# A change to a kernel

A Trainium2 kernel in raw Bass. Each change is traced through the code before it is run; then its result is given, and at the end why.

## The inputs

From the reference program:

~~~python
D_MODEL = 1024
BATCH = 1
SEQ = 256
DEPTH = 1
HEAD_DIM = 64
GRID_W = 64
NA_HEADS = 8
NA_KH_MAX = 8
NA_KW = 16
NA_QCB = NA_KW
NA_SPAN = 2 * NA_KW
SW_HEADS = 8
SW_KV_HEADS = 2
SW_WINDOW = 128
SW_BLOCK = 128
T5_BUCKETS = 32
T5_MAX_DIST = 128
FFN_HIDDEN = -(-8 * D_MODEL // (3 * 256)) * 256
A_W = NA_HEADS * HEAD_DIM
B_QW = SW_HEADS * HEAD_DIM
B_KVW = SW_KV_HEADS * HEAD_DIM
IN_WIDTHS = [A_W, A_W, A_W, B_QW, B_KVW, B_KVW, D_MODEL, D_MODEL]
IN_WIDTH = sum(IN_WIDTHS)
IN_SPLITS = list(np.cumsum(IN_WIDTHS)[:-1])
RMS_EPS = 1e-6
NEG_INF = -1e30
CHUNK = 64
MIX_WIDTH = D_MODEL
RET_WIDTH = MIX_WIDTH // 2
RWKV_WIDTH = MIX_WIDTH - RET_WIDTH
RET_HEADS = 4
RET_HEAD_DIM = RET_WIDTH // RET_HEADS
RWKV_HEAD_DIM = 64
RWKV_HEADS = RWKV_WIDTH // RWKV_HEAD_DIM
DECAY_LORA = 64
AAA_LORA = 64
GATE_LORA = 128
RWKV_COLS = 3 * RWKV_WIDTH + DECAY_LORA + AAA_LORA + GATE_LORA
IN_COLS = 4 * RET_WIDTH + RWKV_COLS
N_GROUPS = 4
EXPERTS_PER_GROUP = 8
TOP_K = 2
def setup_inputs(seed=0):
    out = dict(first_inputs(seed))
    for name, value in second_inputs(seed + 1).items():
        if name != "x":
            out[name + "_2"] = value
    return out
def setup_inputs(seed=0):
    import zlib
    import numpy as np
    out = dict(_drawn_inputs(seed))
    spreads = {}
    factors = {'q_norm_a': 3.502,
     'k_norm_a': 3.23,
     'q_norm_b': 4.144,
     'k_norm_b': 4.974,
     'sink_b': 6.514,
     't5_table': 3.097,
     'ret_gn_gain_2': 3.738,
     'rwkv_k_k_2': 3.939,
     'rwkv_gn_gain_2': 7.001,
     'norm2_gain_2': 2.877,
     'b_route_group_2': 8.0,
     'b_route_expert_2': 3.577,
     'final_norm_gain_2': 2.852}
    for name, (base, spread) in spreads.items():
        noise = np.random.default_rng([zlib.crc32(name.encode()), seed]).standard_normal(out[name].shape)
        drawn = base * np.exp(spread * noise) if base else spread * noise
        out[name] = __import__('jax').numpy.asarray(drawn.astype(out[name].dtype))
    for name, factor in factors.items():
        out[name] = (out[name] * factor).astype(out[name].dtype)
    return out
~~~

## The kernel

This version passes the check below. Parts that the changes do not touch are left out, as marked.

~~~python
from contextlib import ExitStack
import numpy as np
import concourse.bass as bass
from concourse import mybir
F32 = mybir.dt.float32
F32R = mybir.dt.float32r
I32 = mybir.dt.int32
ALU = mybir.AluOpType
ACT = mybir.ActivationFunctionType
AX = mybir.AxisListType.X
P = 128
T = 256
NT = T // P
D = 1024
# ... lines 15 to 17 left out
EPS = 1e-6
# ... lines 19 to 27 left out
RET_H, RET_D = 4, 128
# ... lines 29 to 33 left out
E = 32
EG = 4
CAP = 32
NG = E // EG
# ... lines 38 to 42 left out
QUAD = 2 * SLOT
NQ = 4
B0 = NSLOT * SLOT
def layout(*fields, base=0):
    at, out = base, {}
# ... lines 48 to 57 left out
LE = layout(("G", 256), ("Gw", 256), ("sg", 512), ("h", 512), ("GT", 256), ("gap", 256))
# ... lines 59 to 78 left out
ROWS = layout(("sink", 8), ("brt", 36), ("ret_gn", 512), ("rw_gn", 512))
def constants():
# ... lines 81 to 106 left out
    half = RET_D // 2
# ... lines 108 to 120 left out
def t5_one_hot():
    rel = np.arange(-(T - 1), T + 1)
    half, exact = 16, 8
# ... lines 124 to 275 left out
def build(nc, A, out):
# ... lines 277 to 284 left out
    MB = [b for b in range(8) if b not in last]
    MB += last
    with ExitStack() as ctx:
        def sb(name, shape, dt=F32):
            return ctx.enter_context(nc.sbuf_tensor(name, shape, dt))
        def sem(name):
            return ctx.enter_context(nc.semaphore(name))
# ... lines 292 to 301 left out
        xn = sb("xn", [P, NT, D])
# ... lines 303 to 311 left out
        st = sb("st", [P, 256])
        rt = sb("rt", [P, 1024])
        cnt = sb("cnt", [P, 2], I32)
        gain3 = sb("gain3", [P, DK])
        psum = ctx.enter_context(nc.psum_tensor("psum", [P, 8, 512], F32))
# ... lines 317 to 348 left out
        eps_col = st[:, 176:179]
# ... lines 350 to 383 left out
        S = [xn[:, c // 2, 512 + 256 * (c % 2):768 + 256 * (c % 2)].rearrange("p (i v) -> p i v", v=64) for c in range(NCH)]
        centred = piece(LM["gap"][0], P)
        PC = sb("PC", [P, 4, NCH])
        quad = [piece(QUAD * n, EG, 4 * 512) for n in range(NQ)]
        quad = [[q[:, j] for j in range(EG)] for q in quad]
# ... lines 389 to 395 left out
        GT = area(LE, "GT", NT, P, of=spent)
        sg, hh = (spent[:, LE[n][0]:LE[n][1]] for n in ("sg", "h"))
        hhT = area(LE, "sg", 4, P, of=spent)
        final_gain = rows[:, ROWS["ret_gn"][0]:ROWS["ret_gn"][0] + D]
        dd = featL[:, 4:8, :].rearrange("p a b -> p (a b)").rearrange("p (n c) -> p n c", n=2)
        SPLIT = {2: (featL[:, 4:8, :].rearrange("p a b -> p (a b)"), spent[:, LE["sg"][0]:LE["h"][1]]),
                 3: (final_gain, late[:], spent[:, LE["GT"][0]:LE["gap"][1]])}
        def held(at, j, lo):
            if at < NQ + 2:
                return quad[at][j][:, lo:lo + 512]
# ... lines 406 to 419 left out
        e2, gp, w1, w2 = (rt[:, 598 + 2 * n:600 + 2 * n] for n in range(4))
# ... lines 421 to 431 left out
        down0_filled = sem("down0_filled")
# ... lines 433 to 443 left out
        dve_step = sem("dve_step")
        act_step = sem("act_step")
        rms_ready = sem("rms_ready")
# ... lines 447 to 476 left out
        count_ready = sem("count_ready")
        quad_in = [[sem(f"quad_in{n}_{k}") for k in range(4)] for n in range(NQ + 1)]
        quad_in.append([sem("x_place_in")])
        quad_in.append({j: sem(f"split_place_in{j}") for j in SPLIT})
        pieces_read = sem("pieces_read")
        onehot_ready = sem("onehot_ready")
        shares_ready = sem("shares_ready")
        at_copied = sem("at_copied")
        u_first = sem("u_first")
        y_first = sem("y_first")
        centre_ready = sem("centre_ready")
        merge_ready = sem("merge_ready")
        oh1_ready = sem("oh1_ready")
        gathered = sem("gathered")
        xg_ready = sem("xg_ready")
        silu_ready = sem("silu_ready")
# ... lines 493 to 499 stand in the diff
        d1_ready = sem("d1_ready")
        scattered = sem("scattered")
        shifted = sem("shifted")
        factor_ready = sem("factor_ready")
        out_ready = sem("out_ready")
        out_done = sem("out_done")
        rpb = A["rpb"]
        RPB = rpb.shape[1]
        rpb_copies = nc.dram_tensor("rpb_copies", (8, GRID_W, RPB), F32, kind="Internal").ap()
# ... lines 509 to 512 left out
        def unit(name, *parts):
            uname[name] = len(units)
            units.append(parts)
# ... lines 516 to 520 left out
        unit(("br", 0), (0, 4, D, kxn(A["w_branch_a"], 0, D)))
        unit(("br", 1), (0, 4, D, kxn(A["w_branch_b"], 0, D)))
# ... lines 523 to 527 left out
        for u in range(-(-FFK // 4)):
            kn = min(4, FFK - 4 * u)
            unit(("down", u), (0, kn, D, A["w_down"][512 * u:512 * u + kn * P, :].rearrange("(k p) n -> p k n", p=P)))
# ... lines 531 to 538 left out
        for n, parts in enumerate(units):
            loads_so_far[n % NSLOT] += 16 * len(parts)
            unit_level.append(loads_so_far[n % NSLOT])
# ... lines 542 to 556 left out
        last_fill[("down", 5)] = ("down", 1, 1)
# ... lines 558 to 563 left out
        def chunk(name, c, view, hi, last):
            chunk_of[name, c] = len(chunks)
            chunks.append((name, view, hi))
            chunk_last.append(last)
# ... lines 568 to 588 left out
        for n in range(FFK // 2):
            chunk(("down", n // 2), n % 2, lambda of, n=n: wview(("down", n // 2), 0, of)[:, 2 * (n % 2):2 * (n % 2) + 2, :],
                  ring[(FFK + n) % 4],
                  ("down", 1, 1) if n == FFK // 2 - 1 else None)
# ... lines 593 to 601 left out
        before, taken = [], {}
        for g, (_, _, hi) in enumerate(chunks):
            before.append(taken.get(hi))
# ... lines 605 to 633 left out
        def bank(*key):
            return psum[:, index[key] % 8, :]
# ... lines 636 to 638 left out
            def link(self, ins):
                ins.then_inc(self.sem, 1)
                self.n += 1
                self.eng.wait_ge(self.sem, self.n)
# ... lines 643 to 649 left out
        moe_w = {"gate": A["w_gate_2"], "up": A["w_up_2"], "down": A["w_down_2"]}
        QUADS_PER_GROUP = 6
        ALLQ = NG * QUADS_PER_GROUP
        PLACES = (2, 3, 1, 0)
        ONCE = (2, 1, 2, 2)
        FIRST = [(*PLACES, NQ, NQ + 1)] * 2 + [(PLACES[0], NQ + 2, *PLACES[1:], NQ)] * 2
        def once(r, pair, q, j):
            return isinstance(r, int) and isinstance(pair, int) and pair * 12 + q < NQ + ONCE[j]
        def quad_place(r, pair, q, j):
            if not isinstance(r, int):
                return PLACES[q % NQ]
            if once(r, pair, q, j):
# ... lines 662 to 667 stand in the diff
            return [quad[at][j][:, 512 * n:512 * n + 512] for n in range(4)] if (at, j) in SPACED else [quad[at][j]]
        def quad_level(r, pair, q, j):
            more = 16 * (len(first_parts(quad_place(r, pair, q, j), j)) - 1)
            if not isinstance(r, int):
                less = 16 if q % NQ >= NQ - ONCE[j] else 0
                return r * (12 * 16) + pair * (3 * 16) + (q // NQ + 1) * 16 - less + more
            if once(r, pair, q, j):
                return 16 + more
            return pair * (3 * 16) + ((q - ONCE[j]) // NQ + 1) * 16 + more
# ... lines 677 to 681 left out
        def _(sp):
            for t in range(NT):
                nc.sync.dma_start(x[:, t, :], A["x"][t * P:(t + 1) * P, :]).then_inc(x_in[t], 16)
            for n, parts in enumerate(units):
                if n >= NSLOT:
                    old = names[n - NSLOT]
                    if old in last_fill:
                        wait_filled(sp, *last_fill[old])
                    else:
                        sp.wait_ge(down_read, 2 * old[1] + 2)
                if n == 0:
                    off, k, w, src = parts[0]
                    for h in range(2):
                        cols_ = slice(w // 2 * h, w // 2 * (h + 1))
                        nc.sync.dma_start(piece(off, k, w)[:, :, cols_], src[:, :, cols_]).then_inc((first_in, slot_in[0])[h], 16)
# ... lines 697 to 699 left out
            def load_quad(r, pair, q, read=None, pieces=range(4)):
                gp, q6 = q // QUADS_PER_GROUP, q % QUADS_PER_GROUP
                kind, half = ("gate", "up", "down")[q6 // 2], q6 % 2
                e0 = pair * (2 * EG) + gp * EG
                w = moe_w[kind][e0:e0 + EG] if isinstance(e0, int) else moe_w[kind][bass.ds(e0, EG)]
                w = w.rearrange("j (p k) n -> p j (k n)", p=P)
                for j in pieces:
                    assert not once(r, pair, q, j)
                    if once(r, pair, q - NQ, j):
                        sp.wait_ge(pieces_read, 4 * FIRST[j].index(quad_place(r, pair, q, j)) + (j + 1))
                    elif read is not None:
                        sp.wait_ge(pieces_read, read + (j + 1))
                    at = quad_place(r, pair, q, j)
                    nc.sync.dma_start(quad[at][j], w[:, j, 2048 * half:2048 * half + 2048]).then_inc(quad_in[at][j], 16)
            def first_load(at, j, *steps, lo=0, hi=4):
                q = FIRST[j].index(at)
                w = moe_w[("gate", "up", "down")[q // 2]][j].rearrange("(p k) n -> p (k n)", p=P)
                col = 2048 * (q % 2)
                for n, part in enumerate(first_parts(at, j)):
                    if lo <= n < hi:
                        if steps:
                            wait_filled(sp, *steps[n])
                        nc.sync.dma_start(part, w[:, col:col + part.shape[1]]).then_inc(quad_in[at][j], 16)
                    col += part.shape[1]
            def moe_stream(r, first):
                if first:
                    inv = lambda *names: [("inv", *name) for name in names]
                    wait_filled(sp, "ro", NT - 1)
                    first_load(2, 0, ("natl", "K", 1), ("natl", "V", 1), ("vraw", 1), *inv(("P2", 1)))
                    first_load(2, 1, *inv(("P2T", 1), ("X1", 1), ("P4", 1), ("P4T", 1)))
                    wait_emptied(sp, "mat", "Aak", 1)
                    first_load(NQ, 0, *inv(("T16T", 0), ("Z1", 0), ("Z1", 1), ("X4", 1)))
                    first_load(3, 3, ("mat", "Arb", 1), *inv(("Z2", 0), ("Z2", 1)), ("mT", 0, 0))
                    sp.wait_ge(mixed_ready, 1)
                    first_load(2, 2, ("Q", 0), ("Q", 1), ("gn", 0), ("gn", 1))
                    first_load(NQ, 1, *inv(("TT", 0), ("TT", 1)), ("WT", 0), ("WT", 1))
                    first_load(3, 2, ("mat", "Ark", 1), ("St", 1), ("U", 2, 1), ("mT", 1, 0))
                    sp.wait_ge(mixed_ready, NT)
                    wait_filled(sp, "U", NCH - 1, 1)
                    first_load(2, 3)
                    wait_filled(sp, "Y", 1, 1)
                    first_load(3, 0)
                    first_load(3, 1)
                    sp.wait_ge(mixed_ready, 2 * NT)
                    first_load(NQ, 2)
                    first_load(1, 2)
                    first_load(NQ + 2, 3, hi=2)
                    wait_filled(sp, "wo2", 0, 1)
# ... lines 748 to 750 left out
                    wait_filled(sp, "wo2", 1, 0)
                    first_load(1, 3)
                    first_load(0, 0)
                    wait_filled(sp, "wo2", 1, 1)
                    first_load(NQ + 2, 2)
                    first_load(NQ + 2, 3, lo=2)
                    first_load(0, 1)
                    first_load(0, 2)
                    wait_filled(sp, "logit", NT - 1)
                    first_load(NQ, 3)
                    sp.wait_ge(xn_ready, 2 * NT)
                    sp.wait_ge(scattered, 2 * NT)
                    first_load(NQ + 1, 0)
                    load_quad(0, 0, NQ + 1, pieces=(1,))
# ... lines 765 to 773 stand in the diff
                        load_quad(r, 0, q)
                    with sp.Fori(0, NG // 2 - 1) as pair:
                        for q in range(NQ, 12 + NQ):
                            load_quad(r, pair + q // 12, q % 12, r * (4 * ALLQ) + pair * 48 + 4 * (q - NQ))
                    for q in range(NQ, 12):
                        load_quad(r, NG // 2 - 1, q, r * (4 * ALLQ) + 4 * (ALLQ - 12 + q - NQ))
            moe_stream(0, True)
            sp.wait_ge(count_ready, 1)
            most = sp.value_load(cnt[0:1, 0:1], min_val=0, max_val=T)
            with sp.If(most > CAP):
                with sp.Fori(1, ROUNDS) as r:
                    with sp.If(most > r * CAP):
# ... lines 786 to 792 stand in the diff
        @block.gpsimd
        def _(pool):
            lo = COLS["norm3"][0]
            for a in range(8):
                nc.gpsimd.dma_start(gain3[16 * a:16 * a + 16, :],
                                    A["cols"][:, lo + a:lo + a + 1].rearrange("(b k) a -> b (k a)", k=DK),
                                    allow_slow_non_contiguous=True).then_inc(gain3_in, 16)
            pool.wait_ge(rpb_copied, 16)
            for h in range(8):
                for half in range(2):
                    src = bass.AP(tensor=rpb_copies.tensor, offset=h * GRID_W * RPB + (5 - half) * 31 + 15,
                                  ap=[[RPB - 1, GRID_W], [31, 6], [1, GRID_W]])
                    nc.gpsimd.dma_start(biasA[64 * half:64 * half + 64, h], src).then_inc(biasA_in, 16)
# ... lines 806 to 809 left out
            def link(ins):
                ins.then_inc(share_step, 1)
                steps[0] += 1
                pool.wait_ge(share_step, steps[0])
# ... lines 814 to 817 left out
            link(ptt(oh1, oh1, bc(w1, E), ALU.mult))
            link(ptt(oh2, oh2, bc(w2, E), ALU.mult))
            ptt(comb, oh1, oh2, ALU.add).then_inc(comb_ready, 1)
            pool.wait_ge(pieces_read, 8)
            nc.gpsimd.dma_start(final_gain, A["final_gain"].to_broadcast([P, D])).then_inc(gain_in, 16)
        @block.tensor
        def _(pe):
            begun = set()
            def begin(*key):
# ... lines 827 to 831 left out
                return psum[:, n % 8, :]
            def end(ins):
                ins.then_inc(filled, 1)
            mm, tr = nc.tensor.matmul, nc.tensor.transpose
            def mm_halves(o, lhs, rhs, start, stop):
                for r in (slice(0, 64), slice(64, 128)):
                    ins = mm(o[r], lhs[:, r], rhs, start=start, stop=stop, skip_group_check=True)
# ... lines 839 to 845 left out
            def norm_T():
                for t in range(NT):
                    for h in range(2):
                        transposes(("nt", 0, t, h), [xn[:, t, (4 * h + k) * P:(4 * h + k + 1) * P] for k in range(4)],
# ... lines 850 to 856 left out
            def spread(n):
                b = begin("rb", n)
                pe.wait_ge(diag_ready, n)
                end(mm(b[:, 0:T], con("ones"), diag.rearrange("p t q -> p (t q)"), start=True, stop=True))
            def mm3(o, lhs, rhs, start, stop):
                mm(o, lhs[0], rhs[0], start=start, stop=False, skip_group_check=True)
                mm(o, lhs[0], rhs[1], start=False, stop=False, skip_group_check=True)
                return mm(o, lhs[1], rhs[0], start=False, stop=stop, skip_group_check=True)
# ... lines 865 to 1033 left out
            for c in RW_ORDER:
# ... lines 1035 to 1040 left out
                if c == 0:
                    b = begin("ss")
                    pe.wait_ge(kk2_ready, 1)
                    for f in range(4):
                        ins = mm(b[32 * f:32 * f + 32, 0:T], con("same")[:, 0:P:4], kk2[:, f, :], start=True, stop=True,
                                 skip_group_check=True)
# ... lines 1047 to 1239 left out
            def u_state(banks, c):
# ... lines 1241 to 1243 left out
                for i in range(4):
                    for par in range(2):
                        r = head_rows(par)
                        ins = mm(banks[par][head_rows(c % 2), 64 * i:64 * i + 64], WT[r, i, CH * c:CH * c + CH], S[c][r, i, :],
                                 start=False, stop=True, skip_group_check=True)
# ... lines 1249 to 1325 left out
            ybank = {(t, n): psum[:, MB[2 * t + n], :] for t in range(NT) for n in range(2)}
            wait_emptied(pe, "logit", 1)
            def busy(n):
                for _ in range(n):
                    mm(psum[:, MB[4], 0:P], ident, ident, start=True, stop=True)
            for t in range(NT):
                for n in range(2):
                    ins = mm(ybank[t, n], ident, x[:, t, 512 * n:512 * n + 512], start=True, stop=False, skip_group_check=True)
                    ins.then_inc(scattered, 1)
            b = begin("rank")
            pe.wait_ge(route_ready, 1)
            mm_halves(b[:, 0:E], con("before"), selr[:, 0, :], True, True)
            mm_halves(b[:, E:2 * E], con("ones"), selr[:, 0, :], True, False)
            end(mm_halves(b[:, E:2 * E], con("before"), selr[:, 1, :], False, True))
            b = begin("count")
            for t in range(NT):
                ins = mm_halves(b[:, 0:E], con("ones"), selr[:, t, :], t == 0, t == NT - 1)
# ... lines 1343 to 1349 stand in the diff
                def expert_ready(q, j):
                    pe.wait_ge(quad_in[place(q, j)][j], quad_level(r, pair, q, j))
                def gather(step):
                    bank_, ks = GATHERS[step]
                    b = psum[:, MB[bank_], :].rearrange("p (k s) -> p k s", k=4)
                    for k in ks:
                        for t in range(NT):
                            ins = mm(b[:, k - ks[0], :], xn[:, t, k * P:(k + 1) * P],
                                     G[:, t].rearrange("p e s -> p (e s)"), start=t == 0, stop=t == NT - 1)
# ... lines 1359 to 1362 left out
                for m in range(2):
                    for half in range(2):
                        if m == 0 and half == 1:
                            if isinstance(n, int) and n == 0:
                                wait_emptied(pe, "count")
                            gather(2)
                        q = 6 * gp + 2 * m + half
                        for k in range(4):
                            if m == 0 and (half, k) in GATHERED_AT:
                                pe.wait_ge(xg_ready, 3 * n + GATHERED_AT.index((half, k)) + 1)
                            for j in range(EG):
                                if k == 0:
                                    expert_ready(q, j)
                                ins = mm(psum[32 * j:32 * j + 32, MB[4 + m], :], xg[:, 4 * half + k, 32 * j:32 * j + 32],
                                         held(place(q, j), j, 512 * k), start=half == 0 and k == 0,
                                         stop=half == 1 and k == 3, skip_group_check=True)
                                if k == 3:
                                    ins.then_inc(pieces_read, 1)
                pe.wait_ge(shares_ready, n + 1)
                b = psum[:, MB[6], 0:2 * P].rearrange("p (t q) -> p t q", t=NT)
# ... lines 1383 to 1386 left out
                b = psum[:, MB[7], :].rearrange("p (k s) -> p k s", k=4)
# ... lines 1388 to 1391 left out
                def down(q, j, k, half):
                    at_ = 1024 * (k % 2) + 512 * half
                    return mm(psum[32 * j:32 * j + 32, MB[4 + half], :], hhT[:, k, 32 * j:32 * j + 32],
                              held(place(q, j), j, at_), start=k == 0, stop=k == 3, skip_group_check=True)
                q = 6 * gp + 4
                for k in range(2):
                    for half in range(2):
                        for j in range(EG):
                            if k == 0 and half == 0:
                                expert_ready(q, j)
                            ins = down(q, j, k, half)
# ... lines 1403 to 1408 stand in the diff
                            if k == 2 and half == 0:
                                expert_ready(q, j)
                            ins = down(q, j, k, half)
                            if k == 3 and half == 1:
                                ins.then_inc(pieces_read, 1)
                    if half == 0:
                        ins.then_inc(down0_filled, 1)
                pe.wait_ge(gt_ready, n + 1)
                for half in range(2):
                    pe.wait_ge((d0_ready, d1_ready)[half], n + 1)
# ... lines 1419 to 1431 stand in the diff
            most = pe.value_load(cnt[0:1, 0:1], min_val=0, max_val=T)
            with pe.If(most > CAP):
                with pe.Fori(1, ROUNDS) as r:
                    with pe.If(most > r * CAP):
                        moe_round(r)
        @block.scalar
        def _(act):
            a = Steps(act, act_step)
            fn = nc.scalar.activation
            empty = lambda ins, *key: a.empty("act", ins, *key)
            def squares(n, ready):
                fn(warm[:], eps_col[:, 0:1], ACT.Sqrt)
                for t in range(NT):
                    ready(t)
                    s = st[:, 2 * n + t:2 * n + t + 1]
                    a.link(fn(xn[:, t, :], x[:, t, :], ACT.Square, accum_out=s))
                    fn(s, s, ACT.Sqrt, scale=1.0 / D, bias=eps_col[:, 0:1]).then_inc(rms_ready, 1)
            n_roots = [0]
            def root(lo, n, d, k):
                n_roots[0] += 1
                act.wait_ge(var_ready, n_roots[0])
                s = st[:, lo:lo + n]
                fn(s, s, ACT.Sqrt, scale=1.0 / d, bias=eps_col[:, k:k + 1]).then_inc(root_ready, 1)
            def high_part(g, *also):
# ... lines 1456 to 1465 left out
                fn(high, view, ACT.Copy).then_inc(hi_ready, 1)
            def high_resid(n, j):
                wait_emptied(act, "nt", n, j)
                low, high = (ffn_v, ffn_parts[0]) if n == 1 else (featL, featR)
                fn(high[:, 2 * j:2 * j + 2, :], low[:, 2 * j:2 * j + 2, :], ACT.Copy).then_inc(feat_hi, 1)
            def spread(n):
                wait_filled(act, "rb", n)
                empty(fn(inv_rows, bank("rb", n)[:, 0:T], ACT.Copy), "rb", n)
            def high_features():
                for t in range(NT):
                    for h in range(2):
                        wait_emptied(act, "nt", 0, t, h)
                        fn(featR[:, 4 * h:4 * h + 4, t * P:(t + 1) * P],
                           featL[:, 4 * h:4 * h + 4, t * P:(t + 1) * P], ACT.Copy).then_inc(feat_hi, 1)
# ... lines 1480 to 1498 left out
            def qk_moved(*names):
                for name in names:
                    nk = 2 if name == "kb" else 4
                    for t in range(NT):
                        wait_filled(act, "qkT", name, t)
                        empty(fn(dsts[name][:, :, t * P:(t + 1) * P],
                                 bank("qkT", name, t)[:, 0:nk * P].rearrange("p (k q) -> p k q", k=nk),
                                 ACT.Copy, scale=colp(name)), "qkT", name, t)
            act.wait_ge(ident_in, 32)
            for n in range(9):
# ... lines 1509 to 1516 left out
                empty(fn(nat[:, :, lo:lo + 256], bank("p1", u, c).rearrange("p (t n) -> p t n", t=NT), ACT.Copy), "p1", u, c)
                if n == 5:
                    wait_filled(act, "t5")
                    empty(fn(tb_sb, bank("t5")[:, 0:REL], ACT.Copy), "t5")
# ... lines 1521 to 1524 left out
            def high_moved(*key):
                h, t = key[1:] if key[0] == "oT" else (key[2], key[1])
                wait_filled(act, *key)
                fn(featR[:, 4 * h:4 * h + 4, t * P:(t + 1) * P],
                   bank(*key).rearrange("p (k q) -> p k q", k=4), ACT.Copy).then_inc(feat_hi, 1)
# ... lines 1530 to 1585 left out
            for u in range(FFK // 2):
# ... lines 1587 to 1591 left out
                fn(hT_parts[0][:, 2 * u:2 * u + 2, :], hTl[:, 2 * u:2 * u + 2, :], ACT.Copy).then_inc(hT_hi, 1)
# ... lines 1593 to 1597 left out
            squares(2, lambda t: wait_emptied(act, "down", t, 1))
            high_part(first["rw", 3] + 2)
            for n, c in enumerate(RW_ORDER):
# ... lines 1601 to 1607 left out
                if c == 3:
# ... lines 1609 to 1615 left out
                    fn(kk2, kk, ACT.Square).then_inc(kk2_ready, 1)
# ... lines 1617 to 1619 left out
                if c == 1:
# ... lines 1621 to 1623 left out
                    fn(Eex, Le, ACT.Exp, scale=-DECAY).then_inc(decay_ready, 1)
# ... lines 1625 to 1639 left out
            for name, dst in (("q", rqT), ("k", rkT)):
                for t in range(NT):
                    wait_filled(act, "rT", name, t)
                    empty(fn(dst[:, :, t * P:(t + 1) * P], bank("rT", name, t).rearrange("p (k q) -> p k q", k=4), ACT.Copy),
# ... lines 1644 to 1646 left out
            def token_rows(w):
                for t in range(NT):
                    wait_filled(act, "natl", w, t)
                    empty(fn(natl[w][:, t, :], bank("natl", w, t), ACT.Copy), "natl", w, t)
            token_rows("A")
            for t in range(NT):
                wait_filled(act, "ro", t)
                empty(fn(xn[:, t, 0:512], bank("ro", t), ACT.Copy), "ro", t)
            for par in range(2):
                wait_filled(act, "mat", "AT", par)
                fn(o32T[:, :, 4 * par:4 * par + 4, :], bank("mat", "AT", par).rearrange("p (t i q) -> p t i q", t=NT, i=4),
                   ACT.Copy).then_inc(at_copied, 1)
            token_rows("K")
            dst = {"P2": P2, "P2T": P2T, "P4": P4, "P4T": P4T, "P8T": P8T, "T16T": TT, "T32T": TT, "TT": TT, "Z1": Z, "Z2": Z}
            for name, who in INVERSE:
                if who == "act":
                    for t in range(NT):
                        wait_filled(act, "inv", name, t)
                        empty(fn(dst[name][:, t].rearrange("p i q -> p (i q)"), bank("inv", name, t), ACT.Copy), "inv", name, t)
# ... lines 1666 to 1669 left out
                if name == "Z2":
                    high_moved("mT", 0, 0)
                    root(48, RET_H, RET_D, 1)
                    for t in range(NT):
                        wait_filled(act, "Q", t)
                        empty(fn(Qn[:, t, :], bank("Q", t), ACT.Copy), "Q", t)
                    for t in range(NT):
                        wait_filled(act, "gn", t)
                        empty(fn(gnat[:, t, :], bank("gn", t), ACT.Copy), "gn", t)
            for c in range(2):
                wait_filled(act, "WT", c)
                empty(fn(WT.rearrange("p i (t c q) -> p c t i q", t=NT, c=2)[:, c],
                         bank("WT", c).rearrange("p (t i q) -> p t i q", t=NT, i=4), ACT.Copy), "WT", c)
            def y_moved(t):
                for par in range(2):
                    wait_filled(act, "Y", t, par)
                    yv = ynat[:, t, :].rearrange("p (i a v) -> p i a v", i=4, a=2)[:, :, par, :]
                    empty(fn(yv, bank("Y", t, par)[:, 0:256].rearrange("p (i v) -> p i v", i=4), ACT.Copy), "Y", t, par)
            for c in range(NCH):
# ... lines 1689 to 1691 left out
                r = slice(64 * (c % 2), 64 * (c % 2) + 64)
                wait_filled(act, "U", c, 1)
                empty(fn(Un[r, c // 2, 1, :], bank("U", c, 1)[r, 0:256], ACT.Copy), "U", c, 1)
# ... lines 1695 to 1701 left out
            fn(warm[:], eps_col[:, 0:1], ACT.Sqrt)
            wait_emptied(act, "wo2", 1, 0)
            for t in range(NT):
                part = st[:, 14 + t:15 + t]
                a.link(fn(xn[:, t, 0:768], x[:, t, 0:768], ACT.Square, accum_out=part))
                a.link(fn(part, part, ACT.Identity, scale=1.0 / D, bias=eps_col[:, 0:1]))
            wait_emptied(act, "wo2", 1, 1)
            for t in range(NT):
                s = st[:, 6 + t:7 + t]
                a.link(fn(xn[:, t, 768:], x[:, t, 768:], ACT.Square, accum_out=s))
                fn(s, s, ACT.Sqrt, scale=1.0 / D, bias=st[:, 14 + t:15 + t]).then_inc(rms_ready, 1)
            for t in range(NT):
                wait_emptied(act, "logit", t)
                fn(xn[:, t, :].rearrange("p (k q) -> p k q", k=DK), x[:, t, :].rearrange("p (q k) -> p k q", k=DK), ACT.Copy,
                   scale=st[:, 6 + t:7 + t]).then_inc(xn_ready, 1)
            act.wait_ge(group_ready, 1)
            for t in range(NT):
                fn(e4[:, t, :], e4[:, t, :], ACT.Exp, accum_out=gp[:, t:t + 1]).then_inc(exp_ready, 1)
            act.wait_ge(e2_ready, 1)
            fn(e2, e2, ACT.Exp).then_inc(exp_ready, 1)
            def moe_group(r, pair, gp):
                n = r * NG + pair * 2 + gp
                base = r * (4 * ALLQ) + pair * 48 + gp * 24
                act.wait_ge(pieces_read, base + 8)
                fn(sg, psum[:, MB[4], :], ACT.Silu).then_inc(silu_ready, 1)
                act.wait_ge(hT_filled, n + 1)
                fn(hhT.rearrange("p k s -> p (k s)"), psum[:, MB[7], :], ACT.Copy).then_inc(hT_ready, 1)
                act.wait_ge(down0_filled, n + 1)
                fn(dd[:, 0, :], psum[:, MB[4], :], ACT.Copy).then_inc(d0_ready, 1)
            def moe_round(r):
                with act.Fori(0, NG // 2) as pair:
# ... lines 1733 to 1740 stand in the diff
                        moe_round(r)
# ... lines 1742 to 1758 stand in the diff
            link = v.link
            empty = lambda ins, *key: v.empty("dve", ins, *key)
            tt, ts, stt = nc.vector.tensor_tensor, nc.vector.tensor_scalar, nc.vector.scalar_tensor_tensor
            red = nc.vector.tensor_reduce
            roots = [0]
            def root(ins, ap, meanwhile=None):
                ins.then_inc(var_ready, 1)
                roots[0] += 1
                if meanwhile:
# ... lines 1768 to 1770 left out
            def inverse(n, t):
                dve.wait_ge(rms_ready, NT * n + t + 1)
                s = st[:, 2 * n + t:2 * n + t + 1]
                link(nc.vector.reciprocal(s, s))
                return s
            def norm():
                for t in range(NT):
                    ts(xn[:, t, :], x[:, t, :], inverse(0, t), None, ALU.mult).then_inc(xn_ready, 1)
            def diagonals(n):
                for t in range(NT):
                    ins = ts(diag[:, t, :], ident, inverse(n, t), None, ALU.mult)
# ... lines 1782 to 1789 left out
            def resid_low(n, j):
# ... lines 1791 to 1793 left out
                cols_ = slice(2 * j, 2 * j + 2)
                tt(low[:, cols_, :], v_[:, cols_, :], high[:, cols_, :].bitcast(F32), ALU.subtract).then_inc(feat_lo, 1)
# ... lines 1796 to 1820 left out
            for k, e in enumerate((EPS, 1e-5, 64e-5)):
                nc.vector.memset(eps_col[:, k:k + 1], e).then_inc(eps_ready, 1)
# ... lines 1823 to 1829 left out
            def softmax_in(i):
                br, t, g = i // 4, i // 2 % 2, i % 2
                for par in range(2):
# ... lines 1833 to 1840 left out
                    empty(stt(pr, bank("S", i, par).rearrange("p (a k) -> p a k", a=2), HD ** -0.5, b, ALU.mult, ALU.add),
# ... lines 1842 to 1849 left out
                    ts(m, m, -1.0, None, ALU.mult).then_inc(max_ready, 1)
            tmp = area(L1, "probT", 4, 512)[:, 0:2, :]
            for units_, (s_lo, s_n), lows in zip((((0, 0, 8), (1, 512, 8)), ((3, 1536, 8), (4, 2048, 2))), QK_SUMS, ((6, 7), ())):
                at = s_lo
# ... lines 1854 to 1971 left out
            for n in range(2):
                for t in range(NT):
                    wait_filled(dve, "down", t, n)
# ... lines 1975 to 2071 left out
            stt(centred, con("same"), -1.0 / 64, ident, ALU.mult, ALU.add).then_inc(centre_ready, 1)
# ... lines 2073 to 2152 left out
            def rw_scale(t):
# ... lines 2154 to 2159 left out
                tt(xn[:, t, 512:1024], y, bonus_v[:, t, :], ALU.add).then_inc(mixed_ready, 1)
# ... lines 2161 to 2202 left out
            for t in range(NT):
# ... lines 2204 to 2206 left out
                empty(stt(o, bank("logit", t)[:, 0:36], s, row("brt"), ALU.mult, ALU.add), "logit", t)
# ... lines 2208 to 2220 left out
            link(stt(flat5(lg), flat5(one1), 3 * NEG, flat5(lg), ALU.mult, ALU.add))
# ... lines 2222 to 2231 left out
            empty(stt(rank, bank("rank")[:, 0:NT * E].rearrange("p (t e) -> p t e", t=NT), CHOSEN, selr, ALU.add, ALU.mult), "rank")
            def one_hot(es):
                slots = con("slot").unsqueeze(1).unsqueeze(1).to_broadcast([P, NT, EG, CAP])
                tt(G, slots, rank[:, :, es].unsqueeze(3).to_broadcast([P, NT, EG, CAP]), ALU.is_equal).then_inc(onehot_ready, 1)
            one_hot(slice(0, EG))
            wait_filled(dve, "count")
            empty(red(rt[:, 606:607], bank("count")[:, 0:E], AX, ALU.max), "count")
            nc.vector.tensor_copy(cnt[:, 0:1], rt[:, 606:607]).then_inc(count_ready, 1)
            dve.wait_ge(exp_ready, 16 + NT + 1)
            link(stt(w1, e2, 1.0, gp, ALU.add, ALU.mult))
            nc.vector.reciprocal(w1, w1).then_inc(share_ready, 1)
            def moe_group(r, pair, gp_):
                n = r * NG + pair * 2 + gp_
                base = r * (4 * ALLQ) + pair * 48 + gp_ * 24
                e0 = pair * (2 * EG) + gp_ * EG
                es = slice(e0, e0 + EG) if isinstance(e0, int) else bass.ds(e0, EG)
                def gathered_part(step):
                    bank_, ks = GATHERS[step]
                    lo, nk = ks[0], len(ks)
                    dve.wait_ge(gathered, 3 * n + step + 1)
                    tt(xg[:, lo:lo + nk, :], psum[:, MB[bank_], 0:P * nk].rearrange("p (k s) -> p k s", k=nk),
                       bc(gain3[:, lo:lo + nk], P), ALU.mult).then_inc(xg_ready, 1)
                if not isinstance(n, int) or n:
                    one_hot(es)
                gathered_part(0)
                gathered_part(1)
                dve.wait_ge(onehot_ready, n + 1)
                dve.wait_ge(comb_ready, 1)
                tt(Gw, G, comb[:, :, es].unsqueeze(3).to_broadcast([P, NT, EG, CAP]), ALU.mult).then_inc(shares_ready, 1)
                gathered_part(2)
                dve.wait_ge(pieces_read, base + 16)
                dve.wait_ge(silu_ready, n + 1)
                rows4 = lambda ap: ap.rearrange("s (q k) -> s q k", k=4)
                tt(hh.rearrange("s (k q) -> s q k", k=4), rows4(sg), rows4(psum[:, MB[5], :]), ALU.mult).then_inc(h_ready, 1)
                dve.wait_ge(gt_filled, n + 1)
                dve.wait_ge(scattered, 4 * (n + 1))
                nc.vector.tensor_copy(GT.rearrange("p t q -> p (t q)"), psum[:, MB[6], 0:2 * P]).then_inc(gt_ready, 1)
                dve.wait_ge(pieces_read, base + 24)
                nc.vector.tensor_copy(dd[:, 1, :], psum[:, MB[5], :]).then_inc(d1_ready, 1)
            def moe_round(r):
# ... lines 2272 to 2284 stand in the diff
                        ts(rank, rank, -float(CAP), None, ALU.add).then_inc(shifted, 1)
                        dve.wait_ge(shifted, r)
                        nc.vector.memset(rt[:, 607:608], 0.0)
                        moe_round(r)
# ... lines 2289 to 2302 stand in the diff
    g = {k: np.asarray(v) for k, v in inputs.items()}
    pk = lambda a: np.ascontiguousarray(a.reshape(-1, P).T)
    two = lambda a: np.concatenate([a[0], a[0]])[:, None]
    arrays = {
        "x": g["x"][0],
        "cst": constants(),
        "onehot": t5_one_hot(),
        "cols": np.concatenate([
            pk(g["norm_mix"][0]), pk(g["norm_ffn"][0]), pk(g["norm1_gain_2"][0]), pk(g["norm2_gain_2"][0]),
            two(g["q_norm_a"]), two(g["k_norm_a"]), two(g["q_norm_b"]), two(g["k_norm_b"]),
# ... lines 2313 to 2316 left out
        "final_gain": g["final_norm_gain_2"][None, :],
# ... lines 2318 to 2328 left out
    A = {k: nc.dram_tensor(f"in_{k}", a.shape, F32, kind="ExternalInput").ap() for k, a in arrays.items()}
    out = nc.dram_tensor("out", (T, D), F32, kind="ExternalOutput").ap()
    build(nc, A, out)
    r = _run(nc, [{f"in_{k}": a for k, a in arrays.items()}], core_ids=[0])
    return r.results[0]["out"].reshape(1, T, D)
~~~

## The check

Each version is built for the chip and then run in the instruction-level simulator with its race detector on. The run must end, and the outputs must be finite and agree with the reference within bounds. A version can fail by a data race, a semaphore race, a deadlock, NaN or inf, wrong values, a read of memory that it has not written, or a refusal by the build. The simulator fills memory that was never written with NaN and refuses most reads of bytes that still belong to an earlier tile.

## Change 1, to the kernel above

~~~diff
--- before.py
+++ after.py
@@ -493,7 +493,11 @@
         h_ready = sem("h_ready")
         gt_filled = sem("gt_filled")
         gt_ready = sem("gt_ready")
-        squared = sem("squared")
+        last_in = [sem(f"last_in{j}") for j in range(EG)]
+        tail_square = sem("tail_square")
+        tail_bias = sem("tail_bias")
+        tail_gained = sem("tail_gained")
+        out_ready_act = sem("out_ready_act")
         hT_filled = sem("hT_filled")
         hT_ready = sem("hT_ready")
         d0_ready = sem("d0_ready")
@@ -662,6 +666,7 @@
                 return FIRST[j][q]
             return PLACES[(q - ONCE[j]) % NQ]
         SPACED = ((2, 0), (2, 1), (2, 2), (NQ, 0), (NQ, 1), (3, 3), (3, 2))
+        LAST = (NG // 2 - 1, 2 * QUADS_PER_GROUP - 1)
         def first_parts(at, j):
             if at == NQ + 2:
                 return SPLIT[j]
@@ -765,9 +770,19 @@
                     load_quad(0, 0, NQ + 2, 8, pieces=(0, 2, 3, 1))
                     for q in range(NQ + 3, 12):
                         load_quad(0, 0, q, 4 * (q - NQ))
-                    with sp.Fori(1, NG // 2) as pair:
+                    with sp.Fori(1, NG // 2 - 1) as pair:
                         for q in range(12):
                             load_quad(0, pair, q, pair * 48 + 4 * (q - NQ))
+                    for q in range(11):
+                        load_quad(0, NG // 2 - 1, q, (NG // 2 - 1) * 48 + 4 * (q - NQ))
+                    w = moe_w["down"][E - EG:E].rearrange("j (p k) n -> p j (k n)", p=P)
+                    for k in (2, 3):
+                        for j in range(EG):
+                            if k == 2:
+                                sp.wait_ge(pieces_read, 4 * (ALLQ - 1 - NQ) + (j + 1))
+                            at = quad_place(0, *LAST, j)
+                            nc.sync.dma_start(quad[at][j][:, 1024 * (k - 2):1024 * (k - 1)],
+                                              w[:, j, 1024 * k:1024 * (k + 1)]).then_inc(quad_in[at][j] if k == 2 else last_in[j], 16)
                 else:
                     sp.wait_ge(pieces_read, r * (4 * ALLQ))
                     for q in range(NQ):
@@ -786,7 +801,10 @@
                         moe_stream(r, False)
             for t in range(NT):
                 for n in range(2):
-                    sp.wait_ge(out_ready, 2 * t + n + 1)
+                    if t == NT - 1 and n == 1:
+                        sp.wait_ge(out_ready_act, 1)
+                    else:
+                        sp.wait_ge(out_ready, 2 * t + n + 1)
                     cols_ = slice(512 * n, 512 * n + 512)
                     nc.sync.dma_start(out[t * P:(t + 1) * P, cols_], xn[:, t, cols_]).then_inc(out_done, 16)
             sp.wait_ge(out_done, 16 * 2 * NT)
@@ -1343,7 +1361,7 @@
             end(ins)
             busy(3)
             wait_emptied(pe, "rank")
-            def moe_group(r, pair, gp):
+            def moe_group(r, pair, gp, final=False):
                 n = r * NG + pair * 2 + gp
                 base = r * (4 * ALLQ) + pair * 48 + gp * 24
                 place = lambda q, j: quad_place(r, pair, q, j)
@@ -1403,6 +1421,9 @@
                             if k == 1 and half == 1:
                                 ins.then_inc(pieces_read, 1)
                 q = 6 * gp + 5
+                if final:
+                    last_down(q, pair, down)
+                    return
                 for half in range(2):
                     for k in range(2, 4):
                         for j in range(EG):
@@ -1419,13 +1440,36 @@
                     for t in range(NT):
                         ins = mm(ybank[t, half], GT[:, t, :], dd[:, half, :], start=False, stop=False, skip_group_check=True)
                         ins.then_inc(scattered, 1)
+            def last_down(q, pair, down):
+                for half in range(2):
+                    for j in range(EG):
+                        if half == 0:
+                            pe.wait_ge(quad_in[quad_place(0, pair, q, j)][j], quad_level(0, pair, q, j))
+                        down(q, j, 2, half)
+                for j in range(EG):
+                    pe.wait_ge(last_in[j], 16)
+                    for half in range(2):
+                        ins = down(q, j, 3, half)
+                        if half == 0 and j == EG - 1:
+                            ins.then_inc(down0_filled, 1)
+                    ins.then_inc(pieces_read, 1)
+                pe.wait_ge(gt_ready, NG)
+                for t in range(NT):
+                    for half in range(2):
+                        if t == 0:
+                            pe.wait_ge((d0_ready, d1_ready)[half], NG)
+                        ins = mm(ybank[t, half], GT[:, t, :], dd[:, half, :], start=False, stop=False, skip_group_check=True)
+                        ins.then_inc(scattered, 1)
             def moe_round(r):
                 if isinstance(r, int):
                     for gp in range(2):
                         moe_group(r, 0, gp)
-                with pe.Fori(1 if isinstance(r, int) else 0, NG // 2) as pair:
+                with pe.Fori(1 if isinstance(r, int) else 0, NG // 2 - 1 if isinstance(r, int) else NG // 2) as pair:
                     for gp in range(2):
                         moe_group(r, pair, gp)
+                if isinstance(r, int):
+                    for gp in range(2):
+                        moe_group(r, NG // 2 - 1, gp, final=gp == 1)
             pe.wait_ge(xn_ready, 2 * NT)
             moe_round(0)
             pe.wait_ge(count_ready, 1)
@@ -1733,8 +1777,8 @@
                     for gp in range(2):
                         moe_group(r, pair, gp)
             act.wait_ge(count_ready, 1)
+            most = act.value_load(cnt[0:1, 0:1], min_val=0, max_val=T)
             moe_round(0)
-            most = act.value_load(cnt[0:1, 0:1], min_val=0, max_val=T)
             with act.If(most > CAP):
                 with act.Fori(1, ROUNDS) as r:
                     with act.If(most > r * CAP):
@@ -1742,17 +1786,20 @@
                         act.wait_ge(scattered, r * (4 * NG) + (4 + 4 * NG))
                         fn(st[:, 12:13], eps_col[:, 0:1], ACT.Copy)
             fn(warm[:], eps_col[:, 0:1], ACT.Sqrt)
-            for n in range(2):
-                for t in range(NT):
-                    act.wait_ge(scattered, 4 * NG + (2 * n + t + 1))
+            for t in range(NT):
+                for n in range(2):
+                    act.wait_ge(scattered, 4 * NG + (2 * t + n + 1))
                     s, half = st[:, 8 + t:9 + t], st[:, 10 + t:11 + t]
-                    a.link(fn(xn[:, t, 512 * n:512 * n + 512], psum[:, MB[2 * t + n], :], ACT.Square,
-                              accum_out=s if n else half))
+                    ins = fn(x[:, t, 512 * n:512 * n + 512], psum[:, MB[2 * t + n], :], ACT.Square, accum_out=s if n else half)
                     if n == 0:
-                        fn(half, half, ACT.Identity, scale=1.0 / D, bias=eps_col[:, 0:1]).then_inc(squared, 1)
+                        ins.then_inc(tail_square, 1)
                     else:
-                        act.wait_ge(squared, t + 1)
+                        a.link(ins)
+                        act.wait_ge(tail_bias, t + 1)
                         fn(s, s, ACT.Sqrt, scale=1.0 / D, bias=half).then_inc(rms_ready, 1)
+            act.wait_ge(tail_gained, 1)
+            act.wait_ge(factor_ready, NT)
+            fn(xn[:, 1, 512:1024], xn[:, 1, 512:1024], ACT.Copy, scale=st[:, 9:10]).then_inc(out_ready_act, 1)
         @block.vector
         def _(dve):
             v = Steps(dve, dve_step)
@@ -2272,13 +2319,15 @@
                 if isinstance(r, int):
                     for g in range(2):
                         moe_group(r, 0, g)
+                    held_count.append(dve.value_load(cnt[0:1, 0:1], min_val=0, max_val=T))
                 with dve.Fori(1 if isinstance(r, int) else 0, NG // 2) as pair:
                     for g in range(2):
                         moe_group(r, pair, g)
+            held_count = []
             dve.wait_ge(gain3_in, 16 * 8)
+            dve.wait_ge(count_ready, 1)
             moe_round(0)
-            dve.wait_ge(count_ready, 1)
-            most = dve.value_load(cnt[0:1, 0:1], min_val=0, max_val=T)
+            most = held_count[0]
             with dve.If(most > CAP):
                 with dve.Fori(1, ROUNDS) as r:
                     with dve.If(most > r * CAP):
@@ -2289,14 +2338,33 @@
                         dve.wait_ge(scattered, r * (4 * NG) + (4 + 4 * NG))
                         nc.vector.memset(rt[:, 608:609], 0.0)
             dve.wait_ge(gain_in, 16)
-            for t in range(NT):
+            def gained(t, n):
+                dve.wait_ge(scattered, 4 * NG + (2 * t + n + 1))
+                cols_ = slice(512 * n, 512 * n + 512)
+                return tt(xn[:, t, cols_], psum[:, MB[2 * t + n], :], final_gain[:, cols_], ALU.mult)
+            def bias(t):
+                dve.wait_ge(tail_square, t + 1)
+                half = st[:, 10 + t:11 + t]
+                ts(half, half, 1.0 / D, EPS, ALU.mult, ALU.add).then_inc(tail_bias, 1)
+            def factor(t):
                 dve.wait_ge(rms_ready, NT * 4 + t + 1)
                 s = st[:, 8 + t:9 + t]
                 nc.vector.reciprocal(s, s).then_inc(factor_ready, 1)
                 dve.wait_ge(factor_ready, t + 1)
-                for n in range(2):
-                    cols_ = slice(512 * n, 512 * n + 512)
-                    stt(xn[:, t, cols_], psum[:, MB[2 * t + n], :], s, final_gain[:, cols_], ALU.mult, ALU.mult).then_inc(out_ready, 1)
+            def scaled(t, n):
+                y = xn[:, t, 512 * n:512 * n + 512]
+                ts(y, y, st[:, 8 + t:9 + t], None, ALU.mult).then_inc(out_ready, 1)
+            link(gained(0, 0))
+            bias(0)
+            link(gained(0, 1))
+            link(gained(1, 0))
+            factor(0)
+            scaled(0, 0)
+            bias(1)
+            gained(1, 1).then_inc(tail_gained, 1)
+            scaled(0, 1)
+            factor(1)
+            scaled(1, 0)
 def kernel(**inputs):
     import concourse.bacc as _bacc
     from concourse.bass_utils import run_bass_kernel_spmd as _run
~~~

### Trace

1. Hunks in order.
 - Semaphores: `squared` is removed; `last_in[0..3]`, `tail_square`, `tail_bias`, `tail_gained` and `out_ready_act` are added.
 - `LAST = (3, 11)` is added.
 - SP load stream, round 0: the `Fori` runs pairs 1 and 2. Pair 3 is unrolled for q 0..10, and q 11 is loaded as two column halves per expert.
 - SP output: the fourth block waits on `out_ready_act`.
 - PE: `moe_group` gains `final`. `last_down` reorders the last matmuls and scatters, and pair 3 is unrolled.
 - ACT: `value_load` moves before round 0. The tail's Square now writes `x` instead of `xn`, and one block is scaled on ACT.
 - DVE: `value_load` moves inside round 0. The tail is split into `gained`, `bias`, `factor` and `scaled`.

2. SP trips. NG=8 and `ALLQ`=48. The old pair 3 waited for `pair * 48 + 4 * (q - NQ)` plus j+1. At q=0 that is 128+j+1, and the unrolled call gives 3*48-16, the same. For q=11 the old level is 144+28+j+1 = 172+j+1, and the new one is `4 * (ALLQ - 1 - NQ) + (j + 1)` = 4*43+j+1, equal. In `load_quad` with pair=3, `once(0,3,q,j)` asks 36+q < 6 at most, which is false, so the assert holds. `once` for q-4 is false too.

3. Data of the split load. `E - EG:E` is 28:32, and e0 for pair 3, gp 1 is 24+4=28. For k=2 the destination is 0:1024 and the source 2048:3072. For k=3 they are 1024:2048 and 3072:4096. PE reads `at_ = 1024 * (k % 2) + 512 * half`: k=2 gives 0 or 512, k=3 gives 1024 or 1536. The columns agree. The k=3 load has no wait of its own, but SP issued it after the k=2 waits for all j, so the place is free.

4. Levels. `quad_in[at][j]` still rises by 16 once for the last piece, so `quad_level(0, 3, 11, j)` and the round-1 levels keep their meaning. The k=3 half is guarded by `pe.wait_ge(last_in[j], 16)`. Each DMA has its own semaphore for this wait, so no partial completions of two DMAs can be confused. Later reloads of the place wait for `pieces_read` 192, which PE raises only after `last_in`.

5. `last_down` accumulation. k=0 and 1 precede it with start at k=0. Then k=2 runs for both halves, and k=3 per j for halves 0 and 1. Each output (bank MB[4+half], partitions 32j) gets k=0..3 once with start only at k=0, so interleaving leaves the sum intact. `down0_filled` is raised by j=3, half 0, the last writer of MB[4]. The Trainium skill's TensorE page states that matmuls start and finish in program order, so the increment covers earlier j. ACT then reads MB[4] while PE writes MB[5], a different bank.

6. `pieces_read` gains four increments after the half-1 matmuls, reaching 144+24+24=192. DVE's `base + 24` is 192, so its copy of MB[5] follows the last write. `gt_ready`, `d0_ready` and `d1_ready` each reach 8, matching NG. Does PE wait for something produced only after its own scatter? GT's wait is `scattered, 4 * (n + 1)` = 32: the initial 4 plus 28 from seven groups. It is already met, so there is no cycle.

7. Scatter order. The last group raises `scattered` to 33, 34, 35, 36 for (0,0), (0,1), (1,0), (1,1). Both tails wait for `4 * NG + (2 * t + n + 1)`, which is 33..36 in that order. If overflow rounds run, their order is half-major, but ACT and DVE wait inside the loop for `r * (4 * NG) + (4 + 4 * NG)`, the whole round, before the tail. Values are complete either way.

8. `x` as Square's scratch. Is it still read? Its identity matmuls precede `scattered` 4, and SP waits for `scattered, 2 * NT` before `first_load(NQ + 1, 0)`, whose semaphore is named `x_place_in`. That place serves pair 0 only, and PE reads it long before 33. ACT's own reads are earlier. Output and input widths are 512, and the accumulator goes to `st` as before. `xn` is written by `gained` only after 33 or more; the gathers that read `xn` are earlier on PE.

9. Statistics. ACT writes `half`, raises `tail_square`; DVE's `bias` waits t+1, rewrites it as half/D+EPS and raises `tail_bias`; ACT waits t+1 before Sqrt. `s` goes through `a.link`. Two `rms_ready` increments remain, so the old levels 9 and 10 hold. Deadlock test: DVE `bias(0)` needs Square(0,0); ACT's Sqrt for t=0 needs `bias(0)`; `factor(0)` needs that Sqrt; `bias(1)` needs Square(1,0), which follows Sqrt 0 on ACT; Sqrt 1 needs `bias(1)`; `factor(1)` follows. The chain always advances.

10. DVE neighbours. `scaled(0,0)`, `scaled(0,1)` and `scaled(1,0)` each read what a linked `gained` wrote, and `factor` waits for its own reciprocal. `gained(1,1)` is not read again on DVE. ACT reads that block after `tail_gained` 1 and `factor_ready` 2. `out_ready` reaches 1, 2, 3 for the first three output blocks, and `out_ready_act` orders the fourth. `gained` has one PSUM input and one SBUF input, legal for VectorE. `final_gain` is guarded by the kept `gain_in` wait.

11. Count registers. DVE and ACT each wait for `count_ready` before loading `cnt`, and the printed lines never rewrite `cnt` afterwards. `held_count` is bound before `moe_round(0)` is called, and later rounds pass a non-int r, so the list holds one entry.

12. PSUM in the tail. Can ACT and DVE meet on one bank? Square(0,0) and `gained(0,0)` both wait only for 33, and both read MB[0]. The old DVE read followed `rms_ready`, so that order is lost. Both accesses only read, so neither value depends on the order as a memory race. Yet the Trainium skill's PSUM page lists a ScalarE read against a VectorE read on one bank and quadrant as a collision on the chip. This suspicion stays open: whether the simulator counts two reads as a bank conflict is not shown by the code.

13. Weighing. Load split, levels, accumulation, scatter counts and tail handshakes all close. The riskiest access is DVE's `gained` reading the bank that ACT squares. It would be B if reads count against reads, and a hardware hazard in any case. A detector of unordered accesses normally needs a writer, and PE's writes to each bank are ordered by `scattered`. The forecast leans to a pass, with B as the main alternative.

Verdict before the run: it passes the check (chance of passing: 66 in 100).

### Result

The version failed with a data race.

~~~text
PsumBankConflict: PSUM bank conflict (core 0): Activation READ(psum) and the earlier DVE READ(psum) both use PSUM bank 0, partitions 0-31, and nothing orders them: the earlier instruction is DVE instruction #548 and engine Activation is only synchronized with DVE instructions through #546.
Prior Instruction I-10193 : DVE TensorTensor wait:S[scattered]>=33 out=[dt.float32@xn_set:[[2048, 128], [1, 512]]] in=[dt.float32@psum_set:[[4096, 128], [1, 512]], dt.float32@rows_set+44:[[1068, 128], [1, 512]]] op=AluOpType.mult  update:S[dve_step]++1
Current Instruction I-8742 : ACT Activation wait:S[scattered]>=33 out=[dt.float32@x_set:[[2048, 128], [1, 512]], dt.float32@st_set+10:[[256, 128], [1, 1]]] in=[dt.float32@psum_set:[[4096, 128], [1, 512]], 0, 1, 0] func=ActivationFunctionType.Square  update:S[tail_square]++1
~~~

## Trying a fix

Step 12 found this: I-8742 is ACT's Square(0,0), I-10193 DVE's `gained(0, 0)`; both wait only for `scattered` 33 and read bank 0. The other three banks share the gap. Each Square must signal its completion, and each `gained` must wait for it, `bias` keeping its matching count.

~~~diff
--- before.py
+++ after.py
@@ -1792,8 +1792,7 @@
                     s, half = st[:, 8 + t:9 + t], st[:, 10 + t:11 + t]
                     ins = fn(x[:, t, 512 * n:512 * n + 512], psum[:, MB[2 * t + n], :], ACT.Square, accum_out=s if n else half)
-                    if n == 0:
-                        ins.then_inc(tail_square, 1)
-                    else:
-                        a.link(ins)
+                    ins.then_inc(tail_square, 1)
+                    if n == 1:
+                        act.wait_ge(tail_square, 2 * t + 2)
                         act.wait_ge(tail_bias, t + 1)
                         fn(s, s, ACT.Sqrt, scale=1.0 / D, bias=half).then_inc(rms_ready, 1)
@@ -2341,8 +2340,9 @@
             def gained(t, n):
                 dve.wait_ge(scattered, 4 * NG + (2 * t + n + 1))
+                dve.wait_ge(tail_square, 2 * t + n + 1)
                 cols_ = slice(512 * n, 512 * n + 512)
                 return tt(xn[:, t, cols_], psum[:, MB[2 * t + n], :], final_gain[:, cols_], ALU.mult)
             def bias(t):
-                dve.wait_ge(tail_square, t + 1)
+                dve.wait_ge(tail_square, 2 * t + 1)
                 half = st[:, 10 + t:11 + t]
                 ts(half, half, 1.0 / D, EPS, ALU.mult, ALU.add).then_inc(tail_bias, 1)
~~~

The four Squares raise `tail_square` to 1, 2, 3, 4, and each `gained` reads its bank only after the matching count. `bias` waits for 1 and 3; ACT waits for its own 2 and 4 before Sqrt, which replaces the link. The new deadlock risk closes: `bias(0)` precedes `gained(1, 0)`, and `bias(1)` precedes `gained(1, 1)`. A hidden fault in the final ACT scaling is possible, but its waits look complete, so a pass is likely. Chance of passing: 91 in 100.

The patched version passed the check.

The run confirms that the counted waits clear the conflict and that no second fault shows in this check; the patched version was not run on a chip. The patch cures the fault for all four banks. It gives up the overlap of the two reads of one bank, while reads of different banks may still overlap. The `scattered` wait kept in `gained` is implied by ACT's. No hunk was tested alone.

## Why change 1 failed

A wait on the matmul that filled a bank orders each reader after PE, but not the two readers against each other. The checker counts two reads of one bank in the same 32-partition quadrant by different engines as a conflict when nothing orders them.

In the kernel before the change DVE's read stood behind `dve.wait_ge(rms_ready, NT * 4 + t + 1)`. That comes from ACT's Sqrt, after both Squares of the token block, so the reads were ordered.

A run on a chip would be at risk too. The PSUM page of the Trainium skill says overlapping ScalarE and VectorE reads of one bank and quadrant raise `PSUM_COLLISION` and mostly return wrong data.

The trace in hindsight. Step 12 found the pair and the lost `rms_ready` order, then left it open. Step 13 leaned to a pass on "A detector of unordered accesses normally needs a writer". That was assumed, and the run refutes it for PSUM banks.

Step 9 covered the handshakes on `half` and `s`, but the bank needs its own: `bias(0)`, DVE's first wait for `tail_square`, follows `gained(0, 0)`. Step 13's "tail handshakes all close" holds for those statistics and for progress, not for the bank.

Step 7's "Values are complete either way" concerns PE's writes only and does not order the two readers.

To carry over. When two engines access one PSUM bank in the same 32-partition quadrant, look for a wait that orders one access after the other, also when both only read; a shared wait on the matmul that filled the bank does not order its two readers.
